# A change to a kernel

A Trainium2 kernel in raw Bass. Each change is traced through the code before it is run; then its result is given, and at the end why.

## The inputs

From the reference program:

~~~python
D_MODEL = 1024
BATCH = 1
SEQ = 512
DEPTH = 1
CHUNK = 64
EPS = 1e-6
SSD_WIDTH = D_MODEL // 2
SSD_HEAD_DIM = 64
SSD_HEADS = SSD_WIDTH // SSD_HEAD_DIM
SSD_GROUPS = 2
SSD_HEADS_PER_GROUP = SSD_HEADS // SSD_GROUPS
SSD_STATE = 128
CONV_WIDTH = 4
SSD_CONV_CH = SSD_WIDTH + 2 * SSD_GROUPS * SSD_STATE
DIFF_WIDTH = D_MODEL - SSD_WIDTH
DIFF_HEADS = 4
DIFF_VDIM = DIFF_WIDTH // DIFF_HEADS
DIFF_QKDIM = DIFF_VDIM // 2
ROPE_DIM = DIFF_QKDIM // 4
ROPE_THETA = 500000.0
Q_BLOCK = 128
QK_COLS = DIFF_HEADS * 2 * DIFF_QKDIM
SPLITS = (SSD_WIDTH,
          SSD_WIDTH + SSD_CONV_CH,
          SSD_WIDTH + SSD_CONV_CH + SSD_HEADS,
          SSD_WIDTH + SSD_CONV_CH + SSD_HEADS + QK_COLS,
          SSD_WIDTH + SSD_CONV_CH + SSD_HEADS + 2 * QK_COLS)
IN_COLS = SPLITS[-1] + DIFF_WIDTH
MIX_WIDTH = SSD_WIDTH + DIFF_WIDTH
PEER_HEADS = 8
N_KEYS = 128
N_EXPERTS = N_KEYS * N_KEYS
PEER_KEY_DIM = 256
PEER_HALF = PEER_KEY_DIM // 2
PEER_TOPK = 16
def setup_inputs(seed: int = 0) -> dict:
    key = jax.random.key(seed)
    ks = jax.random.split(key, 24)
    f32 = jnp.float32
    nrm = lambda k, shape, sc: jax.random.normal(k, shape, f32) * sc
    L = DEPTH
    dt0 = jnp.exp(jax.random.uniform(ks[5], (L, SSD_HEADS), f32) * (math.log(0.1) - math.log(0.001)) + math.log(0.001))
    return {
        'x': nrm(ks[0], (BATCH, SEQ, D_MODEL), 1.0),
        'mix_norm_w': 1.0 + nrm(ks[1], (L, D_MODEL), 0.05),
        'w_in': nrm(ks[2], (L, D_MODEL, IN_COLS), D_MODEL ** -0.5),
        'conv_w': nrm(ks[3], (L, CONV_WIDTH, SSD_CONV_CH), CONV_WIDTH ** -0.5),
        'conv_b': nrm(ks[4], (L, SSD_CONV_CH), 0.02),
        'dt_bias': dt0 + jnp.log(-jnp.expm1(-dt0)),
        'a_log': jnp.log(jax.random.uniform(ks[6], (L, SSD_HEADS), f32, 1.0, 16.0)),
        'd_skip': 1.0 + nrm(ks[7], (L, SSD_HEADS), 0.1),
        'ssd_norm_w': 1.0 + nrm(ks[8], (L, SSD_WIDTH), 0.05),
        'q_norm_w': 1.0 + nrm(ks[9], (L, DIFF_QKDIM), 0.05),
        'k_norm_w': 1.0 + nrm(ks[10], (L, DIFF_QKDIM), 0.05),
        'lambda_q1': nrm(ks[11], (L, DIFF_QKDIM), 0.1),
        'lambda_k1': nrm(ks[12], (L, DIFF_QKDIM), 0.1),
        'lambda_q2': nrm(ks[13], (L, DIFF_QKDIM), 0.1),
        'lambda_k2': nrm(ks[14], (L, DIFF_QKDIM), 0.1),
        'subln_w': 1.0 + nrm(ks[15], (L, DIFF_VDIM), 0.05),
        'w_out': nrm(ks[16], (L, MIX_WIDTH, D_MODEL), MIX_WIDTH ** -0.5),
        'ffn_norm_w': 1.0 + nrm(ks[17], (L, D_MODEL), 0.05),
        'peer_w_q': nrm(ks[18], (L, D_MODEL, PEER_HEADS * PEER_KEY_DIM), D_MODEL ** -0.5),
        'peer_sub_keys': nrm(ks[19], (L, PEER_HEADS, 2, N_KEYS, PEER_HALF), PEER_HALF ** -0.5),
        'peer_u': nrm(ks[20], (L, N_EXPERTS, D_MODEL), D_MODEL ** -0.5),
        'peer_v': nrm(ks[21], (L, N_EXPERTS, D_MODEL), 0.5),
    }
def setup_inputs(seed=0):
    import zlib
    import numpy as np
    out = dict(_drawn_inputs(seed))
    spreads = {}
    factors = {}
    for name, (base, spread) in spreads.items():
        noise = np.random.default_rng([zlib.crc32(name.encode()), seed]).standard_normal(out[name].shape)
        drawn = base * np.exp(spread * noise) if base else spread * noise
        out[name] = __import__('jax').numpy.asarray(drawn.astype(out[name].dtype))
    for name, factor in factors.items():
        out[name] = (out[name] * factor).astype(out[name].dtype)
    return out
~~~

## The kernel

This version passes the check below. Parts that the changes do not touch are left out, as marked.

~~~python
import math
import numpy as np
import concourse.bass as bass
from concourse import mybir
from contextlib import ExitStack
F32 = mybir.dt.float32
I32 = mybir.dt.int32
U32 = mybir.dt.uint32
BF16 = mybir.dt.bfloat16
ALU = mybir.AluOpType
ACT = mybir.ActivationFunctionType
AXX = mybir.AxisListType.X
P = 128
SEQ, DM = 512, 1024
NB = SEQ // P
KC = DM // P
HALF = 512
SSDW, HD, NH, NG, NST = 512, 64, 8, 2, 128
HPG = NH // NG
STRIP = 32
CONVW, CONVC = 4, 1024
CB = CONVC // P
DH, QKD, VD = 4, 64, 128
RD = 8
EPS = 1e-6
LAMBDA_INIT = 0.8 - 0.6 * math.exp(-0.3 * 0)
PH, TOPK, NKEY, NEXP = 8, 16, 128, 128 * 128
NSLOT = PH * TOPK
NEG = -3.0e38
NHALFW = 4
RING = 5
LAG = 44
MORE = 8
LAST = RING + MORE
HB = NB // 2
HT = HB * P
UNIT = 2 * TOPK
NUNIT = HB * NSLOT // UNIT
NTOK = 4
NGRP = HT // NTOK
FIRSTJ = 64
EXTRA = 16
EPART = P // EXTRA
EROW = NSLOT // EPART
FEW = HT - EXTRA
FEWG = FEW // NTOK
LATE = 5
WARM = 12
ACT_FROM = 0, 0
COL_Z, COL_XBC, COL_DT, COL_Q, COL_K, COL_V = 0, 512, 1536, 1544, 2056, 2568
IN_TILES = (COL_XBC, COL_XBC + 512, COL_Z, COL_Q, COL_K, COL_V)
R_DTB, R_ALOG, R_D, R_QN, R_KN, R_L = 0, 8, 16, 24, 88, 152
NROW = R_L + 4 * 64
C_ID, C_IOTA, C_TRI, C_COS, C_SIN = 0, 128, 256, 384, 384 + NB * RD
NCONST = C_SIN + NB * RD
V_MIX, V_SSD, V_SUB, V_CW, V_CB = 0, 8, 12, 13, 13 + CB * CONVW
V_FIRST = V_CB + CB
V_FFN = V_FIRST + TOPK
V_SUM = V_FFN + KC
V_PART = V_SUM + NH
V_TOKEN = V_PART + EPART
NCOLP = V_TOKEN + EXTRA
COVER = (0, 2, 16), (2, 4, 8), (4, 8, 4), (8, 16, 2)
NCAND = sum((end - first) * n for first, end, n in COVER)
FIRST_OF = [sum((min(a, end) - first) * n for first, end, n in COVER if first < a) for a in range(TOPK)]
def bc(ap, axis, n):
    a = ap.unsqueeze(axis)
    shape = list(a.shape)
    shape[axis] = n
    return a.broadcast_to(shape)
# ... lines 71 to 89 left out
    on = lambda names, b: [(n, b) for n in names.split()]
# ... lines 91 to 93 left out
    def rows(m):
        out = []
        while place[0] < len(stream) and (m or stream[place[0]][0] not in ("ru", "rv")):
            item = stream[place[0]]
            m -= item[0] in ("ru", "rv")
            out.append(item)
            place[0] += 1
        return out
    extra_left = many("eu", 0, EROW)
    def extra(m):
        out = extra_left[:m]
        del extra_left[:m]
        return out
# ... lines 107 to 153 left out
    after = {i: many("x", 9 + i, min(10 + i, 16)) for i in range(8)}
# ... lines 155 to 159 left out
    def head(h, m=0):
        o = on("r0", h)
        for k, name in enumerate(("r1", "r2", "r")):
            o += rows(m // 3 + (k < m % 3)) + on(name, h)
        return o
    def sums_of(h, m=0):
        o = on("t0", h)
        for k, name in enumerate(("t1", "t2", "t")):
            o += rows(m // 3 + (k < m % 3)) + on(name, h)
        return o
    def pick(n, mh=0, ms=0):
        b, q = n // 4, n % 4
        h = b * PH + 2 * q
        return [lambda m=0: head(h, m), lambda m=0: head(h + 1, m), lambda m=0: sums_of(h, m), lambda: on("y", n), lambda: on("yc", n)]
    def whole(n):
        first, second, sums, keys, columns = pick(n)
        return first() + second() + sums() + keys() + rows(n > 0) + columns()
# ... lines 177 to 183 left out
    after = {}
    for i in range(8, 16):
        after[i] = many("W", i + 1, min(i + 2, 16)) + (between[i]() if i in between else rows({8: 3, 13: 1, 14: 3, 15: 0}[i]))
    after[15] = on("T", 2)
# ... lines 188 to 192 left out
    def cost(item):
        kind, n = item
        if kind == "yc":
            return 4.2 if n >= NUNIT else 2.4
        if kind == "y":
            return 1.4 if n >= NUNIT else 1.2
        if kind[0] in "rt" and kind[-1] in "012":
            return {"r0": 0.45, "r1": 1.1, "r2": 0.45, "t0": 0.8, "t1": 0.9, "t2": 0.4}[kind]
        return {"r": 0.6, "t": 0.5, "ru": 1.22, "rv": 1.25, "eu": 1.22, "H": 0.2, "xi": 0.4, "w": 0.6, "ws": 1.0, "oh": 1.0}.get(kind, 0.0)
# ... lines 202 to 252 left out
def block_program(nc, x, x_t, w_in, w_dt, w_out, w_q, keys_t, u, u_t, v, rows, ffn_w, cols, consts, out, away, x_kept):
    ctx = ExitStack()
    with ctx:
        def sb(name, shape, dt=F32):
            return ctx.enter_context(nc.sbuf_tensor(name, shape, dt))
        def sem(name):
            return ctx.enter_context(nc.semaphore(name))
        X = sb("X", [P, NB, DM])
        Y = sb("Y", [P, NB, DM])
        T8 = sb("T8", [P, 2, KC, HT])
        BIG = sb("BIG", [P, NKEY * HT])
        place = [0]
        first_of = {}
        def part(n, name=None):
            if name:
                first_of[name] = place[0]
            place[0] += n
            return BIG[:, place[0] - n:place[0]]
        W = part(NHALFW * 4 * HALF).rearrange("p (a n) -> p a n", a=NHALFW)
        XBC = part(CB * (HT + CONVW - 1), "XBC").rearrange("p (c n) -> p c n", c=CB)
        ROWS = part(NROW)
        ONES = part(P)
        TRIC = part(NCONST - 2 * P)
        Q2F = part(2 * PH * HT)
        Q2 = Q2F.rearrange("p (a n) -> p a n", n=HT)
        XC = Q2F[:, 0:CB * HT].rearrange("p (c n) -> p c n", c=CB)
        Z = Q2F[:, CB * HT:CB * HT + 2 * HALF].rearrange("p (b n) -> p b n", b=2)
        Q = Q2F[:, CB * HT + 2 * HALF:].rearrange("p (b n) -> p b n", b=2)
        K = part(2 * HALF, "K").rearrange("p (b n) -> p b n", b=2)
        QT = part(DH * HT, "QT").rearrange("p (h n) -> p h n", h=DH)
        DABF = part(DM)
        DAB = DABF.rearrange("p (h n) -> p h n", n=P)
        FW = DABF
        SEGF = part(DM, "SEG")
        SEG = SEGF.rearrange("p (g n) -> p g n", g=NG)
        AT = SEGF[:, 0:SEQ]
        DTT = SEGF[:, 0:SEQ]
        PPF = part(4 * HALF, "PP")
        PP = PPF.rearrange("p (a j n) -> p a j n", a=2, j=2)
        XS, XDT, XDTE = PPF[:, 0:SSDW], PPF[:, SSDW:2 * SSDW], PPF[:, 2 * SSDW:3 * SSDW]
        BM = PPF[:, 3 * SSDW:3 * SSDW + NG * NST]
        CBM = PPF[:, 3 * SSDW + NG * NST:].rearrange("p (g n) -> p g n", g=NG)
        ST = part(SSDW, "ST")
        TMP = part(2 * HALF).rearrange("p (a n) -> p a n", a=2)
        FREEJ = -(-place[0] // HT)
        place[0] = FREEJ * HT
        SCA0 = part(4 * HALF).rearrange("p (a n) -> p a n", a=4)
        V = part(NB * HALF, "V").rearrange("p (b n) -> p b n", b=NB)
        KT = part(DH * SEQ).rearrange("p (h n) -> p h n", h=DH)
        SCA1 = part(4 * HALF).rearrange("p (a n) -> p a n", a=4)
        SC = [SCA0, SCA1, V, KT]
        SCR = BIG[:, place[0]:]
        SCRJ = place[0] // HT
        HBUF = BIG[:, :].rearrange("p (j t) -> p j t", t=HT)
        ISELS = SCR[:, 1152:1664].rearrange("p (b j k) -> p b j k", b=HB, j=2)
        CONST = sb("CONST", [P, 2 * P])
        COLS = sb("COLS", [P, NCOLP])
        IDENT = CONST[:, C_ID:C_ID + P]
        IOTA = CONST[:, C_IOTA:C_IOTA + NKEY]
        TRI = TRIC[:, 0:P]
        COS, SIN = TRIC[:, P:P + NB * RD], TRIC[:, P + NB * RD:P + 2 * NB * RD]
        SS = sb("SS", [P, 8 * NB])
        DT = sb("DT", [P, NB, NH])
        DTS = sb("DTS", [P, 6, NB * NH])
        DA = sb("DA", [P, NB, NH])
        ACS = sb("ACS", [P, NB, 2 * NH])
        EACS = sb("EACS", [P, NB, NH])
        DTE = sb("DTE", [P, NB, NH])
        CD = sb("CD", [P, NB, NH])
        AH = sb("AH", [P, NH])
        LOOK = sb("LOOK", [P, 2, TOPK], BF16)
        OF_PART, OF_TOKEN = COLS[:, V_PART:V_PART + EPART], COLS[:, V_TOKEN:V_TOKEN + EXTRA]
        EIDX = DA[:, :, :].rearrange("p b h -> p (b h)")[:, 0:EROW].bitcast(I32)
        EIDXF = CD[:, :, :].rearrange("p b h -> p (b h)")[:, 0:EROW]
        EH = DT[:, :, :].rearrange("p b h -> p (b h)")[:, 0:EROW]
        EHM = DTS[:, 0:4, :].rearrange("p m n -> p (m n)")
        EHT = ACS[:, :, :].rearrange("p b n -> p (b n)")[:, 0:EXTRA]
        EY = X[:, HB + 1, :]
        UV = sb("UV", [P, RING, DM])
        SMALL = sb("SMALL", [P, 64])
        MX = sb("MX", [P, 2, 2])
        NMX = sb("NMX", [P, 2, 2])
        SUMS = sb("SUMS", [P, DH * NB, 2])
        RS = sb("RS", [P, 3, DH])
        NSQ = sb("NSQ", [P, NB, NG + DH])
        LAM = sb("LAM", [P, 6])
        LT = TMP[:, 0, 0:QKD]
        DIAG = TMP[:, 0, 0:2 * P].rearrange("p (b n) -> p b n", n=P)
        XW = Y[:, 0:2, :].rearrange("p b (c n) -> p (b c) n", n=HT)
        NORM0 = TMP[:, 1, 0:HT]
        SQT = Q2F[:, 0:KC * HT].rearrange("p (c n) -> p c n", n=HT)
        WC = sb("WC", [P, 8])
        G = sb("G", [P, NB, NSLOT])
        IDX = sb("IDX", [P, HB, NSLOT], I32)
        H = sb("H", [P, 2, UNIT])
        HG = sb("HG", [P, 2, UNIT])
        KT3 = sb("KT3", [P, 4, HT])
        EALL, EOWN, ETOK = KT3[:, 0, P:2 * P], KT3[:, 1, P:2 * P], KT3[:, 2, P:2 * P]
        SQ = KT3[:, :, :].rearrange("p (b a) n -> p b (a n)", b=2)
        SC_BACK = T8[:, 1].rearrange("p c n -> p (c n)").rearrange("p (a n) -> p a n", a=4)
        def pick_space(kind):
            nh = 4 if kind == 2 else 2
            m, place = (KT3[:, :, :].rearrange("p a n -> p (a n)") if kind == 1 else SCR[:, 0:1152]), [0]
            def part(n):
                place[0] += n
                return m[:, place[0] - n:place[0]]
            table = KT3[:, :, :].rearrange("p a n -> p (a n)") if kind == 2 else part(HALF)
            cand = table[:, HALF - nh * NCAND:HALF] if kind == 1 else part(nh * NCAND)
            return (table.bitcast(BF16), cand.rearrange("p (h c) -> p h c", c=NCAND),
# ... lines 362 to 369 left out
        KEYS_A = Q2F[:, 0:PH * NKEY].rearrange("p (a n) -> p a n", n=NKEY)
        KEYS = Y[:, HB:NB, :].rearrange("p b (a n) -> p (b a) n", n=NKEY)
        ONEHOT = X[:, HB:NB, :].rearrange("p q (a i k) -> p q a i k", a=2, i=NTOK)
        STREAM = [T8[:, 0, 0:4, :].rearrange("p c n -> p (c n)"), T8[:, 0, 4:8, :].rearrange("p c n -> p (c n)"),
                  Y[:, HB, :], Y[:, HB + 1, :]]
        NS = len(STREAM)
        def u_place(j):
            return X[:, j, :] if j in (2, 3) else STREAM[j % NS]
        BANKS = ctx.enter_context(nc.psum_tensor("BANKS", [P, 8, HALF], F32))
        PS = [BANKS[:, i, :] for i in range(8)]
# ... lines 380 to 395 left out
        ut_full, ut_done = sem("ut_full"), sem("ut_done")
        sc_full, mx_ready, exp_done, at_ready, att_full, att_done, pv_full, o_sq = (sem(n) for n in (
            "sc_full", "mx_ready", "exp_done", "at_ready", "att_full", "att_done", "pv_full", "o_sq"))
        yrs_half, yrs_done = sem("yrs_half"), sem("yrs_done")
        res_full, res_free = sem("res_full"), sem("res_free")
# ... lines 401 to 417 left out
        dve_seq, lam_step, lam_act = sem("dve_seq"), sem("lam_step"), sem("lam_act")
        ORDER = work_order()
        nth = lambda names: {s: i for i, s in enumerate(s for s in ORDER if s[0] in names)}
        JOB = {s: n for s, n in nth(("x", "dt", "acs", "z", "q", "k", "v", "qt")).items()}
        fills = [s for s in JOB if s[0] == "x" and s[1] >= CB]
        JOB = {s: n for n, s in enumerate(s for s in JOB if s not in fills)}
        NORMS, TURNS, ROOTS = nth(("N", "F")), nth(("T",)), nth(("q1", "k1", "N"))
        SQUARES, RES = nth(("qs", "ks")), nth(("R0", "R1"))
        ROWSEQ = nth(("ru", "rv", "eu"))
        token_of = lambda g: (EXTRA + NTOK * g) % HT
        UPPER_G = (P - EXTRA) // NTOK
# ... lines 429 to 436 left out
        WEIGHED = {j: n for n, j in enumerate(j for j in range(NKEY) if KW[j])}
        COPIED = {g: n for n, g in enumerate(g for g in range(NGRP) if JS[g] < NKEY)}
        kind_of = lambda n: 2 if n >= NUNIT else int(n >= LATE)
        CHOSEN = nth(("r",))
        EXPS = nth(("e",))
        YTH = nth(("y",))
        DENSE = {t: m for m, t in enumerate(t for t in ORDER if t[0] == "y" and t[1] >= NUNIT)}
        RAW = {n: m for m, n in enumerate(n for step, n in ORDER if step == "y" and ("e", n) in EXPS)}
        POS = {s: i for i, s in enumerate(ORDER)}
        rows_until = lambda step: sum(s[0] in ("ru", "rv", "eu") for s in ORDER[:POS[step]])
        FIRST_V = rows_until(("gm", NGRP - 1))
        def spaces():
            in_use = {"K": RING + 3, "ST": RING + 3, "QT": RING + 4, "SEG": RING + 5, "PP": RING + 5, "V": RING + 6}
            def opened(step, name, at, guard, end):
                first = RING + at // DM if name == "XBC" else rows_until(step) + in_use[name] + 1
                return first_of[name] + at, first, guard, end
# ... lines 453 to 463 left out
        SPACES = spaces()
        LAST_IN = {}
# ... lines 466 to 491 left out
        PLACES = ring_places()
        CLOSED = {}
# ... lines 494 to 498 left out
        def row_place(s):
            k, _, _, at, _ = PLACES[s]
            if k == LAST:
                return Y[:, 0, :]
            return UV[:, k, :] if k < RING else BIG[:, at:at + DM]
        def q_at(half, hj):
            return hj if half else PH + hj % PH
        def abs_count(g):
            return sum(NTOK - ACT_FROM[i % 2] for i in range(g))
        def y_count(kind, b):
            return 1 + NORMS[("NF"[kind - 1], b)]
        def turned(b):
            return (t_done, 2 * KC + TURNS[("T", b)] + 1), (t_late, TURNS[("T", b)] + 1)
        def t_count(b):
            return 2 * TURNS[("T", b)]
        v_bank = lambda b: 1 if b == NB - 1 else 2
        w_bank = lambda i: 0 if PH <= i < 2 * PH else i % 2 + 2 * (i in (16, 17))
        def T_BANK(kind, b):
            return {(1, 1): 4, (1, 3): 4, (2, 2): 6, (2, 3): 4}.get((kind, b), 0)
# ... lines 518 to 529 left out
        WDT = K[:, 0, 0:KC * STRIP]
# ... lines 531 to 533 left out
            def load(b):
                sp.dma_start(X[:, b, :], x[b * P:(b + 1) * P, :]).then_inc(ld_x[b], 16)
            def load_tile(n, mat):
                for half in range(2):
                    s = (2 * n + half) % NHALFW
                    sp.dma_start(W[:, s, :], mat[half]).then_inc(w_full[s], 16)
# ... lines 540 to 602 left out
            def store_block(b):
                sp.wait_ge(used, ROWSEQ[("rv", (b + 1) * NSLOT - 1)] + 1)
                sp.dma_start(out[b * P:(b + 1) * P, :], X[:, b, :]).then_inc(stored, 16)
            def store_half(b, n):
                sp.wait_ge(out_ready, 2 * (b - HB) + n + 1)
                part = slice(n * HALF, (n + 1) * HALF)
                sp.dma_start(out[b * P:(b + 1) * P, part], X[:, b, part]).then_inc(stored, 16)
# ... lines 610 to 615 left out
        def _(pe):
            tile = [0]
            read_by = [(y_free, 6), (y_free, 6)]
            def bank_01(c, signal, count):
                pe.wait_ge(*read_by[c])
                read_by[c] = (signal, count)
                return PS[c]
# ... lines 623 to 644 left out
            def weights_in(halves=2):
                n = tile[0]
                tile[0] += 2
                for half in range(halves):
                    pe.wait_ge(w_full[(n + half) % NHALFW], 16 * ((n + half) // NHALFW + 1))
                return n
            job = [0]
            def next_bank():
                j = job[0]
                job[0] += 1
                if j >= 4:
                    pe.wait_ge(proj_free, j - 3)
                return PS[4 + j % 4]
            def scale_map(half):
                if half == 0:
                    pe.wait_ge(ones_set, 1)
                    pe.wait_ge(sq_v, 1)
                    for c in range(2):
                        last = nc.tensor.matmul(PS[0][:, 0:HT], ONES, SQT[:, c, :], start=(c == 0), stop=(c == 1))
                else:
                    for b in range(2):
                        pe.wait_ge(diag_ready, b + 1)
                        last = nc.tensor.matmul(PS[1][:, b * P:(b + 1) * P], ONES, DIAG[:, b, :], start=True, stop=True)
                last.then_inc(scale_full, 1)
# ... lines 669 to 688 left out
            def x_weights(n, cb, c):
                at = c * (HALF // 2) + cb % 2 * P
                return W[:, (n + cb % 4 // 2) % NHALFW, at:at + P]
            def channels(half, cb, n, bank, signal, halves=(), weights=None):
                src = T8[:, half]
                for c in range(KC):
                    if len(halves) == KC or halves and c % 4 == 0:
                        pe.wait_ge(*halves[c * len(halves) // KC])
                    if weights:
                        wt = weights(n, cb, c)
                    else:
                        wt = W[:, (n + c // 4) % NHALFW, (c % 4) * HALF + cb % 4 * P:(c % 4) * HALF + (cb % 4 + 1) * P]
                    last = nc.tensor.matmul(bank[:, 0:HT], wt, src[:, c, :], start=(c == 0), stop=(c == KC - 1))
                last.then_inc(signal, 1)
            def tokens(b, n, bank, signal, halves=()):
                for c in range(KC):
                    if halves and c % 4 == 0:
                        pe.wait_ge(*halves[c // 4])
                    wt = W[:, (n + c // 4) % NHALFW, (c % 4) * HALF:(c % 4 + 1) * HALF]
                    last = nc.tensor.matmul(bank[:, :], T8[:, b // 2, c, b % 2 * P:(b % 2 + 1) * P], wt,
                                            start=(c == 0), stop=(c == KC - 1))
                last.then_inc(signal, 1)
            def ssd_maps(b):
# ... lines 712 to 721 left out
                for i in range(4):
                    last = nc.tensor.transpose(PS[0][:, i * P:(i + 1) * P], XC[:, i, tok], IDENT)
                last.then_inc(ssd_in, 1)
                for g in range(NG):
                    nc.tensor.transpose(PS[1][:, g * P:(g + 1) * P], XC[:, 4 + g, tok], IDENT)
                for g in range(NG):
                    last = nc.tensor.matmul(PS[1][:, (2 + g) * P:(3 + g) * P], XC[:, 4 + g, tok],
                                            XC[:, 6 + g, tok], start=True, stop=True)
                last.then_inc(ssd_in, 1)
                pe.wait_ge(dab_ready, b + 1)
                for g in range(NG):
                    for h in range(HPG):
                        last = nc.tensor.matmul(PS[2 + g][:, h * P:(h + 1) * P], DAB[:, g * HPG + h, :], TRI,
                                                start=True, stop=True)
                    last.then_inc(seg_full, 1)
            def ssd_products(b):
                tok = slice(b % 2 * P, (b % 2 + 1) * P)
                pe.wait_ge(m_ready, b * NG + NG)
                pe.wait_ge(xdt_ready, 2 * b + 1)
                pe.wait_ge(ssd_in_free, 3 * b + 1)
                for h in range(NH):
                    last = nc.tensor.matmul(PS[0][:, h * HD:(h + 1) * HD],
                                            SEG[:, h // HPG, (h % HPG) * P:(h % HPG + 1) * P],
                                            XDT[:, h * HD:(h + 1) * HD], start=True, stop=True)
                last.then_inc(y_full, 1)
                pe.wait_ge(seg_ready, b * NG + NG)
                if b:
                    pe.wait_ge(st_ready, b)
                    for g in range(NG):
                        last = nc.tensor.matmul(PS[2][:, g * 256:(g + 1) * 256], XC[:, 6 + g, tok],
                                                ST[:, g * 256:(g + 1) * 256], start=True, stop=True)
                    last.then_inc(yoff_full, 1)
                if b == NB - 1:
                    return
                pe.wait_ge(ssd_in_free, 3 * b + 3)
                pe.wait_ge(xdt_ready, 2 * b + 2)
                for g in range(NG):
                    last = nc.tensor.matmul(PS[1][:, g * 256:(g + 1) * 256], BM[:, g * P:(g + 1) * P],
                                            XDTE[:, g * 256:(g + 1) * 256], start=True, stop=True)
                last.then_inc(st_full, 1)
            def scores(i):
                b, h = i // DH, i % DH
                if i % 8 == 0:
                    pe.wait_ge(proj_free, job[0])
                if i >= 2:
                    pe.wait_ge(exp_done, 2 * (i - 1))
                for j in range(2):
                    last = nc.tensor.matmul(PS[4 + 2 * (i % 2) + j][:, 0:P * (b + 1)],
                                            QT[j * QKD:(j + 1) * QKD, h, b % 2 * P:(b % 2 + 1) * P],
                                            KT[j * QKD:(j + 1) * QKD, h, 0:P * (b + 1)], start=True, stop=True)
                    last.then_inc(sc_full, 1)
            def transpose_map(i):
                pe.wait_ge(at_ready, i + 1)
                if i >= 1:
                    pe.wait_ge(att_done, i)
                for kb in range(i // DH + 1):
                    last = nc.tensor.transpose(PS[3][:, kb * P:(kb + 1) * P],
                                               PP[:, i % 2, 0, kb * P:(kb + 1) * P], IDENT)
                last.then_inc(att_full, 1)
            def values(i):
                b, h = i // DH, i % DH
                pe.wait_ge(att_done, i + 1)
                if i % 8 == 0:
                    pe.wait_ge(y_free, 6 * (i // 8 + 1))
                elif h == 0 and v_bank(b) == 2:
                    pe.wait_ge(y_ready, y_count(1, b - 1))
                elif h == 0:
                    bank_01(1, y_ready, y_count(1, b))
                for kb in range(b + 1):
                    last = nc.tensor.matmul(PS[v_bank(b)][:, h * P:(h + 1) * P], AT[:, kb * P:(kb + 1) * P],
                                            V[:, kb, h * P:(h + 1) * P], start=(kb == 0), stop=(kb == b))
                last.then_inc(pv_full, 1)
            wo_at = [0, 0]
            for step, i in ORDER:
                if step == "x":
                    half, cb = i // CB, i % CB
                    if i == 0:
                        n = first_channels()
                    elif cb % 4 == 0:
# ... lines 801 to 822 left out
                elif step == "dt":
                    pe.wait_ge(proj_free, drained("dt", 0))
                    bank = next_bank()
                    for b in range(NB):
                        last = nc.tensor.matmul(bank[:, b * NH:(b + 1) * NH], DTT[:, b * P:(b + 1) * P],
                                                COLS[:, V_SUM:V_SUM + NH], start=True, stop=True)
                    last.then_inc(proj_full, 1)
                elif step == "acs":
                    pe.wait_ge(da_ready, 1)
                    bank = next_bank()
                    for b in range(NB):
                        nc.tensor.matmul(bank[:, b * 16:b * 16 + NH], TRI, DA[:, b, :], start=True, stop=True)
                        last = nc.tensor.matmul(bank[:, b * 16 + NH:b * 16 + 16], ONES, DA[:, b, :],
                                                start=True, stop=True)
                    last.then_inc(proj_full, 1)
                elif step in ("z", "q", "k", "v"):
# ... lines 839 to 912 left out
                elif step == "xi" and i == 1:
                    pe.wait_ge(xi_in, 2)
                    nc.tensor.matmul(PS[7][:, 0:P], ETOK, EALL, start=True, stop=True).then_inc(xi_full, 1)
                elif step == "eh" and i == 2:
                    pe.wait_ge(eh_in, 1)
                    nc.tensor.matmul(PS[7][:, 0:EXTRA], EHM, OF_TOKEN, start=True, stop=True).then_inc(eh_full, 1)
                elif step == "sel":
                    pe.wait_ge(sel_ready, i + 1)
# ... lines 921 to 941 left out
            def v_half(j, t, n):
                return nc.tensor.matmul(PS[6 - 2 * t + n][:, :], HBUF[:, j, t * P:(t + 1) * P],
                                        STREAM[j % NS][:, n * HALF:(n + 1) * HALF], start=(j == 0),
                                        stop=(j == NKEY - 1), skip_group_check=True)
            def v_products(j, t):
                for n in range(2):
                    last = v_half(j, t, n)
                return last
# ... lines 950 to 973 left out
        def _(act):
# ... lines 975 to 990 left out
            job = [0]
            def drain_bank(dst, func=ACT.Copy, view=None, scale=1.0):
                j = job[0]
                job[0] += 1
                act.wait_ge(proj_full, j + 1)
                src = PS[4 + j % 4][:, :] if view is None else view(PS[4 + j % 4])
                nc.scalar.activation(dst, src, func, scale=scale).then_inc(proj_free, 1)
            for step, i in ORDER:
# ... lines 999 to 1015 left out
                elif step == "dt":
                    drain_bank(DT[:, :, :].rearrange("p b h -> p (b h)"), view=lambda t: t[:, 0:NB * NH])
                    act.wait_ge(dt_step, 1)
                    nc.scalar.activation(DTS[:, 1], DTS[:, 0], ACT.Exp, scale=-1.0).then_inc(dt_act, 1)
                    act.wait_ge(dt_step, 2)
                    nc.scalar.activation(DTS[:, 3], DTS[:, 2], ACT.Ln).then_inc(dt_act, 1)
                    nc.scalar.activation(AH[:, :], ROWS[:, R_ALOG:R_ALOG + NH], ACT.Exp).then_inc(dt_act, 1)
                    act.wait_ge(lam_step, 2)
# ... lines 1024 to 1086 left out
                elif step == "A" and i < 2 * DH or step == "E":
                    b = i // DH
                    act.wait_ge(mx_ready, i + 1)
                    if i >= 2:
                        act.wait_ge(att_full, i - 1)
                    for j in range(2):
                        nc.scalar.activation(PP[:, i % 2, j, 0:P * (b + 1)], PS[4 + 2 * (i % 2) + j][:, 0:P * (b + 1)],
                                             ACT.Exp, bias=NMX[:, i % 2, j:j + 1],
                                             accum_out=SUMS[:, i, j:j + 1]).then_inc(exp_done, 1)
                elif step == "B":
                    b = i // DH
                    act.wait_ge(att_full, i + 1)
                    if i:
                        act.wait_ge(pv_full, i)
                    nc.scalar.activation(AT[:, 0:P * (b + 1)], PS[3][:, 0:P * (b + 1)], ACT.Copy)\
                        .then_inc(att_done, 1)
                elif step == "nq":
                    act.wait_ge(pv_full, DH * (i + 1))
                    for h in range(DH):
                        nc.scalar.activation(TMP[:, 1, h * P:(h + 1) * P], PS[v_bank(i)][:, h * P:(h + 1) * P], ACT.Square,
# ... lines 1107 to 1166 left out
                elif step == "y":
                    _, _, _, _, _, POS, _, PAB, _, PLACE = pick_space(kind_of(i))
# ... lines 1169 to 1238 left out
        def _(dve):
            seq = [0]
            def link(ins):
                seq[0] += 1
                ins.then_inc(dve_seq, 1)
                dve.wait_ge(dve_seq, seq[0])
            tt, ts, stt = nc.vector.tensor_tensor, nc.vector.tensor_scalar, nc.vector.scalar_tensor_tensor
            def inverse_mean(dst, src, n):
                link(ts(dst, src, 1.0 / n, EPS, ALU.mult, ALU.add))
                return nc.vector.reciprocal(dst, dst)
            def evacuate_transposes(b):
                dve.wait_ge(t_full, t_count(b) + 1)
                src = PS[2 if b == 2 else T_BANK(1, b)][:, :].rearrange("p (i n) -> p i n", n=P)
                tt(T8[:, b // 2, 0:4, b % 2 * P:(b % 2 + 1) * P], src, bc(WC[:, 0:4], 2, P), ALU.mult).then_inc(t_done, 1)
# ... lines 1253 to 1261 left out
            link(tt(SQT[:, 0:4, :], SQT[:, 0:4, :], SQT[:, 4:8, :], ALU.add))
            tt(SQT[:, 0:2, :], SQT[:, 0:2, :], SQT[:, 2:4, :], ALU.add).then_inc(sq_v, 1)
            for half in range(2):
                if half == 0:
# ... lines 1266 to 1274 left out
                if half:
                    for b in range(2):
                        ts(DIAG[:, b, :], IDENT, SS[:, 2 + b:3 + b], None, ALU.mult).then_inc(diag_ready, 1)
                    dve.wait_ge(ld_t_second, 16)
                    dve.wait_ge(scale_full, 2)
# ... lines 1280 to 1295 left out
            link(tt(DT[:, :, :], DT[:, :, :], bc(ROWS[:, R_DTB:R_DTB + NH], 1, NB), ALU.add))
            stt(DTS[:, 0], dt, -1.0, dt, ALU.mult, ALU.max).then_inc(dt_step, 1)
            dve.wait_ge(dt_act, 1)
            ts(DTS[:, 2], DTS[:, 1], 1.0, None, ALU.add).then_inc(dt_step, 1)
            dve.wait_ge(dt_act, 2)
            link(ts(DTS[:, 4], DTS[:, 2], 1.0, None, ALU.is_equal))
# ... lines 1302 to 1307 left out
            dve.wait_ge(dt_act, 3)
            stt(DA[:, :, :], DT[:, :, :], -1.0, bc(AH[:, :], 1, NB), ALU.mult, ALU.mult).then_inc(da_ready, 1)
            for i in range(2):
                a = ROWS[:, R_L + 128 * i:R_L + 128 * i + QKD]
# ... lines 1312 to 1333 left out
            def head_squares(name, half):
                for b in range(2):
                    dve.wait_ge(qk_sq, 2 * SQUARES[(name + "s", half)] + b + 1)
                    last = nc.vector.reduce_sum(SS[:, 8 * b:8 * b + 8],
                                                SQ[:, b, :].rearrange("p (g d) -> p g d", d=QKD), AXX)
                link(last)
                inverse_mean(SS[:, 0:16], SS[:, 0:16], QKD).then_inc(yrs_half, 1)
            def norm_and_rotate(src, col, root, first, half):
                nw = ROWS[:, col:col + QKD]
                dve.wait_ge(yrs_done, root + 1)
                for b in range(2):
# ... lines 1345 to 1355 left out
                    tt(h3[:, :, 0:RD], t[0], t[1], ALU.subtract)
                    tt(h3[:, :, RD:2 * RD], t[2], t[3], ALU.add).then_inc(qk_ready, 1)
                    dve.wait_ge(qk_ready, first + b + 1)
            def ssd_steps(b):
                if b:
                    dve.wait_ge(seg_full, NG * b)
                nc.vector.tensor_copy(DAB[:, :, :], bc(DA[:, b, :], 2, P)).then_inc(dab_ready, 1)
            def ssd_first(b):
                if b:
                    dve.wait_ge(st_full, b)
                dve.wait_ge(ssd_in_free, 3 * b + 2)
                tt(CBM[:, :, :], PS[1][:, NG * P:2 * NG * P].rearrange("p (g n) -> p g n", n=P),
                   bc(TRI, 1, NG), ALU.mult).then_inc(ssd_in_free, 1)
                dve.wait_ge(ssd_in_free, 3 * b + 3)
                tt(hd3(XDT), hd3(XS), bc(DT[:, b, :], 2, HD), ALU.mult).then_inc(xdt_ready, 1)
                dve.wait_ge(xdt_ready, 2 * b + 1)
                if b < NB - 1:
                    dve.wait_ge(dt_act, 6)
                    tt(hd3(XDTE), hd3(XDT), bc(DTE[:, b, :], 2, HD), ALU.mult).then_inc(xdt_ready, 1)
            def ssd_weighted(b):
                for g in range(NG):
                    dve.wait_ge(seg_exp, NG * b + g + 1)
                    m = SEG[:, g, :].rearrange("p (h n) -> p h n", n=P)
                    tt(m, m, bc(CBM[:, g, :], 1, HPG), ALU.mult).then_inc(m_ready, 1)
            def ssd_second(b):
                y = Y[:, b, 0:SSDW]
                link(tt(hd3(y), hd3(XS), bc(ROWS[:, R_D:R_D + NH], 2, HD), ALU.mult))
                dve.wait_ge(y_full, b + 1)
                tt(y, y, PS[0][:, :], ALU.add).then_inc(y_free, 1)
                dve.wait_ge(y_free, 3 * b + 1)
                if b:
                    dve.wait_ge(yoff_full, b)
                    link(tt(hd3(TMP[:, 0, :]), hd3(PS[2][:, :]), bc(EACS[:, b, :], 2, HD), ALU.mult))
                    tt(y, y, TMP[:, 0, :], ALU.add).then_inc(y_free, 1)
                else:
                    nc.vector.tensor_copy(TMP[:, 0, 0:2], TMP[:, 0, 2:4]).then_inc(y_free, 1)
                dve.wait_ge(y_free, 3 * b + 2)
            def ssd_third(b):
                if b < NB - 1:
                    dve.wait_ge(st_full, b + 1)
                    if b == 0:
                        nc.vector.tensor_copy(ST, PS[1][:, :]).then_inc(st_ready, 1)
                    else:
                        link(tt(hd3(ST), hd3(ST), bc(CD[:, b, :], 2, HD), ALU.mult))
                        tt(ST, ST, PS[1][:, :], ALU.add).then_inc(st_ready, 1)
                    dve.wait_ge(st_ready, b + 1)
                y = Y[:, b, 0:SSDW]
                dve.wait_ge(proj_free, drained("z", b))
                tt(y, y, Z[:, b % 2, :], ALU.mult).then_inc(y_free, 1)
            marks = {}
            def mark(name, ins):
                seq[0] += 1
                ins.then_inc(dve_seq, 1)
                marks[name] = seq[0]
# ... lines 1410 to 1427 left out
            def choose(part, b, h):
                n = b * (PH // 2) + h // 2
                _, _, TOPV, _, TOPS, _, TOPI, _, _, _ = pick_space(kind_of(n))
# ... lines 1431 to 1440 left out
            def choose_sums(part, b, h):
                n = b * (PH // 2) + h // 2
                _, CAND, TOPV, _, TOPS, POS, _, _, _, _ = pick_space(kind_of(n))
# ... lines 1444 to 1455 left out
            def choice_space(n):
                b, q = n // 4, n % 4
                TABLE, _, _, ISELU, TOPS, POS, TOPI, PAB, VAL, PLACE = pick_space(kind_of(n))
                nh = POS.shape[1]
                to = slice((q + 1) * UNIT - nh * TOPK, (q + 1) * UNIT)
                isel = ISELU if b < HB else ISELS[:, b - HB, :, to]
                table = TABLE.rearrange("p (k m) -> p k m", m=2 * TOPK)
                return b, q, nh, to, isel, table, TOPS, POS, TOPI, PAB, VAL, PLACE
# ... lines 1464 to 1479 left out
            def columns_of_choice(n):
# ... lines 1481 to 1492 left out
                else:
                    link(last)
                    stt(IDX[:, b, q * UNIT:(q + 1) * UNIT], isel[:, 1, :], float(NKEY), isel[:, 0, :],
                        ALU.mult, ALU.add).then_inc(idx_ready, 1)
            def softmax_of(g, n, at):
                g3 = g.rearrange("p (h k) -> p h k", k=TOPK)
                link(nc.vector.reduce_sum(SMALL[:, at:at + n], g3, AXX))
                link(nc.vector.reciprocal(SMALL[:, at:at + n], SMALL[:, at:at + n]))
                return tt(g3, g3, bc(SMALL[:, at:at + n], 2, TOPK), ALU.mult)
            def onehots(g):
# ... lines 1503 to 1512 left out
                if g >= FEWG:
                    dve.wait_ge(eh_done, 1)
                    for t in range(t0, t0 + NTOK):
                        last = ts(ONEHOT[:, g % 2, 0, t - t0, :], IOTA, KT3[:, 0, t:t + 1], EHT[:, t:t + 1],
                                  ALU.is_equal, ALU.mult)
                    last.then_inc(oh_i, 1)
# ... lines 1519 to 1521 left out
            def extra_rows(first):
                if first:
                    nc.vector.tensor_copy(ETOK.rearrange("p (t h) -> p t h", h=EPART), bc(IDENT[:, 0:EXTRA], 2, EPART))\
                        .then_inc(xi_in, 1)
                    stt(EALL, ISELS[:, 0, 1, :], float(NKEY), ISELS[:, 0, 0, :], ALU.mult, ALU.add).then_inc(xi_in, 1)
                    return
                dve.wait_ge(xi_full, 1)
                link(tt(EOWN.rearrange("p (k h) -> p k h", h=EPART), PS[7][:, 0:P].rearrange("p (h k) -> p k h", k=EROW),
                        bc(OF_PART, 1, EROW), ALU.mult))
                link(nc.vector.reduce_sum(EIDXF, EOWN.rearrange("p (k h) -> p k h", h=EPART), AXX))
                nc.vector.tensor_copy(EIDX, EIDXF).then_inc(ex_ready, 1)
            for step, i in ORDER:
                b = i // DH
                if step == "cv":
                    convolve(i)
# ... lines 1537 to 1556 left out
                    head_squares("k", i)
                elif step == "q2":
                    norm_and_rotate(Q, R_QN, ROOTS[("q1", i)], 6 * i, i)
                elif step == "k2":
                    norm_and_rotate(K, R_KN, ROOTS[("k1", i)], 2 + 2 * i, i)
                elif step == "A":
                    maps = BANKS[:, 4 + 2 * (i % 2):6 + 2 * (i % 2), :]
                    if i < 2 * DH:
                        dve.wait_ge(sc_full, 2 * i + 2)
                        link(nc.vector.memset(maps[0:64, :, b * P + 64:(b + 1) * P], NEG))
                    else:
                        dve.wait_ge(masked, i - 2 * DH + 1)
                    if i >= 2:
                        dve.wait_ge(exp_done, 2 * (i - 1))
                    nc.vector.reduce_max(NMX[:, i % 2, :], maps[:, :, 0:P * (b + 1)], AXX, negate=True).then_inc(mx_ready, 1)
                    dve.wait_ge(mx_ready, i + 1)
                elif step == "c":
                    n = P * (b + 1)
                    dve.wait_ge(exp_done, 2 * i + 2)
                    link(nc.vector.reciprocal(RS[:, 2, 0:1], SUMS[:, i, 1:2]))
                    link(stt(RS[:, 2, 0:1], SUMS[:, i, 0:1], LAM[:, 4:5], RS[:, 2, 0:1], ALU.mult, ALU.mult))
                    stt(PP[:, i % 2, 0, 0:n], PP[:, i % 2, 1, 0:n], RS[:, 2, 0:1], PP[:, i % 2, 0, 0:n],
                        ALU.mult, ALU.add).then_inc(at_ready, 1)
                    dve.wait_ge(at_ready, i + 1)
                elif step == "N":
                    dve.wait_ge(pv_full, DH * (i + 1))
                    link(nc.vector.reciprocal(RS[:, 0, :], SUMS[:, i * DH:(i + 1) * DH, 0]))
                    link(stt(RS[:, 1, :], RS[:, 0, :], 256.0 / VD, RS[:, 0, :], ALU.mult, ALU.mult))
                    dve.wait_ge(y_sq, NG * (i + 1))
                    dve.wait_ge(o_sq, DH * (i + 1))
                    link(tt(NSQ[:, i, NG:], NSQ[:, i, NG:], RS[:, 1, :], ALU.mult))
                    inverse_mean(NSQ[:, i, :], NSQ[:, i, :], 256).then_inc(yrs_half, 1)
                elif step == "n2":
                    dve.wait_ge(yrs_done, ROOTS[("N", i)] + 1)
                    link(tt(RS[:, 1, :], RS[:, 0, :], NSQ[:, i, NG:], ALU.mult))
                    tt(Y[:, i, SSDW:DM].rearrange("p (h d) -> p h d", d=VD),
                       PS[v_bank(i)][:, :].rearrange("p (h d) -> p h d", d=VD), bc(RS[:, 1, :], 2, VD),
                       ALU.mult).then_inc(y_ready, 1)
                    dve.wait_ge(y_ready, y_count(1, i))
                elif step == "T":
                    evacuate_transposes(i)
                elif step in ("R0", "R1"):
                    c0 = int(step[1])
                    dve.wait_ge(res_full, RES[(step, i)] + 1)
                    if i < HB:
                        dve.wait_ge(ld_x[i], 16)
                    xb = X[:, i, c0 * HALF:(c0 + 1) * HALF]
                    tt(xb, xb, PS[RES[(step, i)] % 2][:, :], ALU.add).then_inc(res_free, 1)
                elif step == "F":
                    dve.wait_ge(sq_done, 3 + i)
# ... lines 1607 to 1611 left out
                    for c, signal in enumerate((f_half, y_ready)):
                        part = slice(c * HALF, (c + 1) * HALF)
                        stt(Y[:, i, part], X[:, i, part], SS[:, i:i + 1], FW[:, part], ALU.mult, ALU.mult)\
                            .then_inc(signal, 1)
                elif step in ("r0", "r1", "r2", "r"):
# ... lines 1617 to 1632 left out
                elif step == "eu":
# ... lines 1634 to 1638 left out
                    dve.wait_ge(row_in[k], 16 * fill)
                    stt(row, row, 1.0, EY, ALU.mult, ALU.mult, accum_out=EH[:, i:i + 1]).then_inc(used, 1)
                elif step in ("ru", "rv"):
                    s, n = ROWSEQ[(step, i)], i // UNIT
# ... lines 1643 to 1645 left out
                    if step == "ru":
                        acc = H[:, n % 2, i % UNIT:i % UNIT + 1]
                        stt(row, row, 1.0, Y[:, n // 4, :], ALU.mult, ALU.mult, accum_out=acc).then_inc(used, 1)
                    else:
                        xb = X[:, n // 4, :]
                        if i:
                            dve.wait_ge(used, ROWSEQ[("rv", i - 1)] + 1)
                        stt(xb, row, HG[:, n % 2, i % UNIT:i % UNIT + 1], xb, ALU.mult, ALU.add).then_inc(used, 1)
                elif step == "H":
                    dve.wait_ge(used, ROWSEQ[("ru", (i + 1) * UNIT - 1)] + 1)
# ... lines 1656 to 1678 left out
                elif step == "fin":
                    dve.wait_ge(x_back, 16)
                    for n in range(2):
                        dve.wait_ge(acc_full, 2 * i + n + 1)
                        xb = X[:, HB + i, n * HALF:(n + 1) * HALF]
                        tt(xb, xb, PS[6 - 2 * i + n][:, :], ALU.add).then_inc(out_ready, 1)
        @block.gpsimd
        def _(pool):
            ROWS_IN_ORDER = list(ROWSEQ)
            def fetch(s):
# ... lines 1689 to 1700 left out
                pool.indirect_dma_start(row_place(s), None, v if kind == "rv" else u,
                                        bass.IndirectOffsetOnAxis(at, 0)).then_inc(row_in[k], 16)
            for s in range(len(ROWSEQ)):
                fetch(s)
def kernel(**inputs):
# ... lines 1706 to 1711 left out
    cols = np.concatenate([
# ... lines 1713 to 1715 left out
        vec("ffn_norm_w").reshape(KC, P).T, np.tile(np.eye(STRIP, NH, dtype=np.float32), (P // STRIP, 1)),
        np.tile(np.eye(EPART, dtype=np.float32), (EXTRA, 1)), np.repeat(np.eye(EXTRA, dtype=np.float32), EPART, axis=0)], axis=1)
# ... lines 1718 to 1740 left out
    args = [nc.dram_tensor(k, a.shape, F32, kind="ExternalInput").ap() for k, a in arrays.items()]
    args.append(nc.dram_tensor("out", (SEQ, DM), F32, kind="ExternalOutput").ap())
    args += [nc.dram_tensor(k, (P, n * HALF), F32, kind="Internal").ap() for k, n in (("away", 3), ("x_kept", 4))]
# ... lines 1744 to 1747 left out
~~~

## The check

Each version is built for the chip and then run in the instruction-level simulator with its race detector on. The run must end, and the outputs must be finite and agree with the reference within bounds. A version can fail by a data race, a semaphore race, a deadlock, NaN or inf, wrong values, a read of memory that it has not written, or a refusal by the build. The simulator fills memory that was never written with NaN and refuses most reads of bytes that still belong to an earlier tile. The race detector takes semaphore waits and drains, with what follows from them, as order. Queue order serves between TensorE's matmuls and transposes, except in the row-tile case below; on another engine it does not order a compute instruction's write after an earlier compute instruction's read, whatever the distance. It also counts as data races, when nothing orders them, two engines on one PSUM bank and 32-partition quadrant, reads included; two matmuls from different row tiles of one tiling mode into one bank and quadrant; and two Pool instructions in which different Q7 cores both read or both write the same 16 partitions, the cores being counted from each operand's start partition. A wait on an engine's compute instruction covers its earlier compute instructions. Most reads of SBUF or PSUM bytes last written under another tensor's name are refused, padding included.

## Change 1, to the kernel above

~~~diff
--- before.py
+++ after.py
@@ -337,6 +337,7 @@
         NSQ = sb("NSQ", [P, NB, NG + DH])
         LAM = sb("LAM", [P, 6])
         LT = TMP[:, 0, 0:QKD]
+        SHARE = TMP[:, 0, 0:P]
         DIAG = TMP[:, 0, 0:2 * P].rearrange("p (b n) -> p b n", n=P)
         XW = Y[:, 0:2, :].rearrange("p b (c n) -> p (b c) n", n=HT)
         NORM0 = TMP[:, 1, 0:HT]
@@ -775,8 +776,12 @@
                 if i >= 1:
                     pe.wait_ge(att_done, i)
                 for kb in range(i // DH + 1):
-                    last = nc.tensor.transpose(PS[3][:, kb * P:(kb + 1) * P],
-                                               PP[:, i % 2, 0, kb * P:(kb + 1) * P], IDENT)
+                    at = slice(kb * P, (kb + 1) * P)
+                    if i < 2 * DH:
+                        last = nc.tensor.transpose(PS[3][:, at], PP[:, i % 2, 0, at], IDENT)
+                    else:
+                        nc.tensor.matmul(PS[3][:, at], PP[:, i % 2, 0, at], IDENT, start=True, stop=False)
+                        last = nc.tensor.matmul(PS[3][:, at], PP[:, i % 2, 1, at], SHARE, start=False, stop=True)
                 last.then_inc(att_full, 1)
             def values(i):
                 b, h = i // DH, i % DH
@@ -1575,8 +1580,13 @@
                     dve.wait_ge(exp_done, 2 * i + 2)
                     link(nc.vector.reciprocal(RS[:, 2, 0:1], SUMS[:, i, 1:2]))
                     link(stt(RS[:, 2, 0:1], SUMS[:, i, 0:1], LAM[:, 4:5], RS[:, 2, 0:1], ALU.mult, ALU.mult))
-                    stt(PP[:, i % 2, 0, 0:n], PP[:, i % 2, 1, 0:n], RS[:, 2, 0:1], PP[:, i % 2, 0, 0:n],
-                        ALU.mult, ALU.add).then_inc(at_ready, 1)
+                    if i < 2 * DH:
+                        stt(PP[:, i % 2, 0, 0:n], PP[:, i % 2, 1, 0:n], RS[:, 2, 0:1], PP[:, i % 2, 0, 0:n],
+                            ALU.mult, ALU.add).then_inc(at_ready, 1)
+                    else:
+                        if i > 2 * DH:
+                            dve.wait_ge(att_full, i)
+                        ts(SHARE, IDENT, RS[:, 2, 0:1], None, ALU.mult).then_inc(at_ready, 1)
                     dve.wait_ge(at_ready, i + 1)
                 elif step == "N":
                     dve.wait_ge(pv_full, DH * (i + 1))
~~~

### Trace

1. The diff has four hunks.
- Hunk 1 adds `SHARE = TMP[:, 0, 0:P]`, 128 fp32 columns at the head of TMP's first half.
- Hunk 2 changes `transpose_map`. For i >= 8 the transpose becomes two matmuls per key block into PS[3], reading both halves of `PP[:, i % 2]`, IDENT and SHARE.
- Hunk 3, DVE step "c", keeps the old `stt` for i < 8. For i >= 8 it writes SHARE, with `at_ready` on that write.
- In the same hunk, for i > 8, a new `dve.wait_ge(att_full, i)` comes first.

2. Is the algebra right? The old code formed A = P0 + r*P1 and transposed it. TensorE computes lhsT.T @ rhs, as the Trainium skill's page on the TensorEngine states. `PP[...,0,at]` against IDENT gives P0 transposed, as [key, query]. `PP[...,1,at]` against diag(r) gives P1 transposed with column q scaled by r_q, and r is per partition of PP, which is the query. The sum is A transposed, so the values are right.

3. Does the accumulation in bank 3 hold? At i = 8, b = 2 and kb runs 0, 1, 2, so columns 0:384 are written. Each kb is a start=True matmul followed at once by a start=False one on the same 128 columns. The Trainium skill's PSUM page says `first_mm` clears the bits of the whole bank over the written quadrants, not the data. The start at kb = 1 therefore clears bits of columns 0:128 only after that group has ended. At i = 15, kb runs 0..3 and fills exactly 512 fp32, one bank. All operands are fp32, full 128-row, in SBUF, and legal for TensorE. Both matmuls use all rows and columns, so no row tiles differ.

4. Who writes PP half 1 before PE reads it? ACT writes it with `.then_inc(exp_done, 1)`. DVE waits `exp_done, 2 * i + 2` before the `ts` that raises `at_ready`, and PE waits `at_ready, i + 1`. At i = 8 these are 18 and 9, so the chain holds. The next ACT write to the same slot is at i = 10, behind `act.wait_ge(att_full, i - 1)`, which is 9 and means map 8 is done. `last` is the matmul that reads half 1, and TensorE matmuls complete in order.

5. Is RS[:, 2, 0:1] settled when `ts` reads it? Both writers are wrapped in `link`, which waits on `dve_seq`. The next "c" rewrites RS only after `dve.wait_ge(at_ready, i + 1)`. SHARE and IDENT start at partition 0, so no quadrant question arises.

6. Does reuse of SHARE between maps race? At i = 9 DVE waits `att_full` >= 9, which is PE's map 8 complete. At i = 15 it waits 15, map 14 complete. At i = 8 there is no wait, but no earlier map read SHARE. The single buffer is protected against itself.

7. Can the new wait deadlock? DVE at c(9) needs map 8. Map 8 needs at_ready 9, already raised by c(8), and att_done 8, from ACT's B(7), which needs att_full 8 and pv_full 7. A cycle would need a PE step before map 8 that waits on DVE work after c(9). `second_attention` is left out, so the placement cannot be read. No printed line forms the cycle.

8. Who else writes TMP[:, 0] before step 8? `ssd_second` does for b = 1..3, and its reader ends with `y_free`, on which DVE waits. XS, XDT, BM and CBM all live in PPF, so E(8) must follow the SSD work of blocks 2 and 3. `values(8)` waits `y_free` 12, which also marks all four blocks done. DIAG and LT are early uses. ACT's "nq" writes `TMP[:, 1, ...]`, the other half. Those users are ordered before the new write or lie outside it.

9. Who takes TMP[:, 0] after the SSD? TMP is a part of BIG, and `row_place` returns `BIG[:, at:at + DM]` for extra ring places, 1024 columns each. The layout order is `ST = part(SSDW, "ST")`, 512 columns, then `TMP = part(2 * HALF)`, 1024 columns. `in_use` in `spaces` names "ST" as an opened place, and its address is `first_of[name] + at`. ST holds only 512 columns, so a 1024-column row placed at the start of ST covers ST 0:512 plus TMP columns 0:512, which is the whole of TMP[:, 0, :]. SHARE is columns 512:640 of that row.

10. When is that place open? `in_use` gives K and ST `RING + 3`, QT `RING + 4`, SEG and PP `RING + 5`, V `RING + 6`. QT is last read by scores(15), and SEG (as AT) and PP by the last maps and products. The rising counts suggest ST opens before QT, while attention of blocks 2 and 3 is still running. That fits the former code, in which ST and TMP[:, 0] had no use after ssd_second(3). TMP[:, 1] is kept for "nq", so an offset of 512 in ST would be a poor place that early. The `opened` calls themselves are left out, so the offset and opening step are inferred.

11. Are rows fetched in that window? `after[i]` for i in 8..15 contains `rows({8: 3, 13: 1, 14: 3, 15: 0}[i])` or a `between` entry, so "ru"/"rv" items are consumed between attention steps. Pool issues `indirect_dma_start(row_place(s), ...)` ahead of consumption. With the place open, a gather writes ST|TMP[:, 0] and DVE's `stt(row, row, 1.0, ...)` reads and rewrites it.

12. What orders those gathers against SHARE? The diff touches none of `spaces`, `ring_places` or `fetch`. A guard set for the end of ST's old life covers ssd_second and the state products, not c(8)..c(15) or the maps. DVE's SHARE write waits on exp_done and att_full, never on row_in or a fetch. PE's read of SHARE waits only on at_ready and att_done. A gather into that row would then be unordered with the SHARE write and the PE read. On some schedules it would also put embedding data into SHARE, or SHARE into a row.

13. Weighing: the algebra, the bank, PP reuse and SHARE's own reuse close. The riskiest access is SHARE in TMP[:, 0] against the ring place that starts at ST. If that place runs over TMP[:, 0] and opens before attention ends, the detector meets the unordered DMA write before any value comparison. The hidden `opened` calls leave some room for a pass. A deadlock from the new wait is less likely. The forecast is a data race.

Verdict before the run: it fails with a data race (chance of passing: 27 in 100).

### Result

The version failed with a data race.

~~~text
RaceCondition: Single-core race (core 0)
WRITE(BIG) without proper synchronization with prior op WRITE(BIG) that updates row_in8 to 16, but this WRITE only waited on row_in8 >= 0. The prior op is SDMA packets on SWDGE queue 0 (qPoolDynamic) engines 0,1,2,3,4,5,6,7,8,9,10,11,12,13,14,15 (#27 on engine 0).
Prior Instruction I-10537 :  PL DMACopy out=[dt.float32@BIG_set+21232:[[32768, 128], [1, 1024]]] in=[dt.float32@u_set:[[1024, 16384], [1, 1024]], dt.int32@IDX_set+27:[[256, 128], [1, 1]], R[Pool_last_index_10535]] queue=qPoolDynamic mode=Copy oob_is_err=True cce_op=AluOpType.bypass single_packet=False ant_dge_precooked=False  update:S[row_in8]+=16
Current Instruction I-7467 : DVE TensorScalarPtr wait:S[dve_seq]>=163 out=[dt.float32@BIG_set+21744:[[32768, 128], [1, 128]]] in=[dt.float32@CONST_set:[[256, 128], [1, 128]], dt.float32@RS_set+8:[[12, 128], [1, 1]]] op0=AluOpType.mult reverse0=False op1=AluOpType.bypass reverse1=False apply_transpose=False is_tensor_scalar_addr=False is_scalar_tensor_tensor=False is_tensor_tensor_scan=False negate_second_output=False  update:S[at_ready]++1
~~~

## Trying a fix

Steps 9 to 12 found it: the gather fills BIG columns 21232 to 22255 (ST plus TMP[:, 0]), and SHARE starts at 21744, unordered by `row_in8`. SHARE needs bytes free from c(8) through map 15; SEGF's upper half, idle beside AT after the SSD, likely serves.

~~~diff
--- before.py
+++ after.py
@@ -338,5 +338,5 @@
         LAM = sb("LAM", [P, 6])
         LT = TMP[:, 0, 0:QKD]
-        SHARE = TMP[:, 0, 0:P]
+        SHARE = SEGF[:, SEQ:SEQ + P]
         DIAG = TMP[:, 0, 0:2 * P].rearrange("p (b n) -> p b n", n=P)
         XW = Y[:, 0:2, :].rearrange("p b (c n) -> p (b c) n", n=HT)
~~~

SHARE leaves the ST row. `ssd_second` waits on `y_full`, so the SSD's reads of SEG precede c(8); AT stays in columns 0:512. A SEG ring place has to wait for AT's last read, in values(15), which TensorE runs after map 15. No space is added. Left-out users of SEGF's upper half, or an earlier opening of it, could still race, and the wait on `att_full` could deadlock. A pass is likelier. Chance of passing: 80 in 100.

The patched version passed the check.

The run confirms that SHARE in SEGF's upper half passes with both matmuls and the `att_full` wait kept; the patched version was not run on a chip. The patch cures the fault by separating the bytes, adds no wait and gives up no part of the change. That the half is idle after the SSD, and that a SEG ring place waits for AT's last read, were guesses at left-out lines; the pass bears them out only for the simulated run.

## Why change 1 failed

The rule is in the check: a write needs a semaphore wait or a drain, or what follows from them, to be ordered with a DMA's write to the same bytes. The Trainium skill's DMA page says the completion semaphore is the ordering available. Before the change the printed step "c" and the maps did not use TMP[:, 0], so they did not meet the gather there. On a chip either write could destroy the other's data, spoiling the diagonal or a fetched row; not run.

The trace in hindsight. Steps 9 to 12 decided it, and the message confirms the place that they inferred.

Step 1 miscounts: the diff has three hunks, not four, and only three are listed there. Step 8 leaves out block 0: the `else` branch of `ssd_second` also writes `TMP[:, 0, 0:2]`. Neither bears on the race.

Step 11 is false in one part: "`after[i]` for i in 8..15 contains" rows. The code next sets `after[15] = on("T", 2)`, so entry 15 does not keep `rows({8: 3, 13: 1, 14: 3, 15: 0}[i])`; the race does not depend on it.

Steps 10 and 12 rested on left-out lines of `spaces`, `ring_places` and `fetch`; the result settles that the place is filled without order against SHARE, but which trip of step "c" raced is not printed. The patched version keeps the matmul pair and the `att_full` wait, so the deadlock that step 7 left open did not occur in the simulator.

To carry over. When a change gives new late use to a scratch view carved from a shared buffer, add up its offset and compare its bytes with every other use of that buffer, DMA destinations included. Where two uses overlap and one writes, check that a wait, a drain or what follows from them orders the two.
